# A change to a kernel

A Trainium2 kernel in raw Bass. Each change is traced through the code before it is run; then its result is given, and at the end why.

## The inputs

From the reference program:

~~~python
D_MODEL = 1024
BATCH = 1
SEQ = 128
DEPTH = 2
DEC_BATCH = 1
DEC_SEQ = 1024
PAST_LEN = 128
GRID_W = 64
N_EVEN = (DEPTH + 1) // 2
N_ODD = DEPTH // 2
ATT_WIDTH = D_MODEL // 2
POOL_WIDTH = D_MODEL - ATT_WIDTH
ATT_HEADS = 4
ATT_DH = ATT_WIDTH // (2 * ATT_HEADS)
ATT_DV = 2 * ATT_DH
Q_BLOCK = 128
ROPE_BASE = 10000.0
POOL_WINDOWS = (2, 4, 8, 16)
POOL_GROUP = POOL_WIDTH // len(POOL_WINDOWS)
GLA_HEADS = 4
GLA_DK_TOTAL = D_MODEL // 2
GLA_DV_TOTAL = D_MODEL
GLA_DK = GLA_DK_TOTAL // GLA_HEADS
GLA_DV = GLA_DV_TOTAL // GLA_HEADS
GATE_RANK = 16
GATE_TEMP = 16.0
CHUNK = 64
ODD_IN = 2 * GLA_DK_TOTAL + 2 * GLA_DV_TOTAL + 2 * GATE_RANK
FFN_HIDDEN = ((8 * D_MODEL + 3 * 256 - 1) // (3 * 256)) * 256
EPS = 1e-6
kernel_name = "hybrid_diffattn_pool_gla_prefix_dit_step"
F32 = jnp.float32
_drawn_inputs = setup_inputs
def setup_inputs(seed: int = 0) -> dict:
    key = jax.random.key(seed)
    ks = jax.random.split(key, 32)
    def nrm(k, shape, scale):
        return jax.random.normal(k, shape, F32) * scale
    D = D_MODEL
    return {
        "x_prompt": nrm(ks[0], (BATCH, SEQ, D), 1.0),
        "x_sample": nrm(ks[1], (DEC_BATCH, DEC_SEQ, D), 1.0),
        "c": nrm(ks[2], (DEC_BATCH, D), 1.0),
        "cache_attn_k": nrm(ks[3], (DEC_BATCH, N_EVEN, PAST_LEN, ATT_HEADS, 2, ATT_DH), 1.0),
        "cache_attn_v": nrm(ks[4], (DEC_BATCH, N_EVEN, PAST_LEN, ATT_HEADS, ATT_DV), 1.0),
        "state_gla": nrm(ks[5], (DEC_BATCH, N_ODD, 2, GLA_HEADS, GLA_DK, GLA_DV), 0.5),
        "c_ctx": nrm(ks[6], (D,), 1.0),
        "norm1_g": 1.0 + nrm(ks[7], (DEPTH, D), 0.05),
        "norm2_g": 1.0 + nrm(ks[8], (DEPTH, D), 0.05),
        "w_mod": nrm(ks[9], (DEPTH, D, 6 * D), 0.5 * D ** -0.5),
        "b_mod": nrm(ks[10], (DEPTH, 6 * D), 0.02),
        "w_in_even": nrm(ks[11], (N_EVEN, D, 3 * ATT_WIDTH + POOL_WIDTH), D ** -0.5),
        "lam_params": nrm(ks[12], (N_EVEN, 4, ATT_DH), 0.1),
        "subln_g": 1.0 + nrm(ks[13], (N_EVEN, ATT_WIDTH), 0.05),
        "w_pool": nrm(ks[14], (N_EVEN, len(POOL_WINDOWS), POOL_GROUP, POOL_GROUP), POOL_GROUP ** -0.5),
        "pool_scale": 1.0 + nrm(ks[15], (N_EVEN, POOL_WIDTH), 0.1),
        "w_out_even": nrm(ks[16], (N_EVEN, D, D), D ** -0.5),
        "w_in_odd": nrm(ks[17], (N_ODD, D, ODD_IN), D ** -0.5),
        "w_gate_up": nrm(ks[18], (N_ODD, 2, GATE_RANK, GLA_DK_TOTAL), GATE_RANK ** -0.5),
        "b_gate": nrm(ks[19], (N_ODD, 2, GLA_DK_TOTAL), 0.1),
        "gla_norm_g": 1.0 + nrm(ks[20], (N_ODD, GLA_DV_TOTAL), 0.05),
        "w_out_odd": nrm(ks[21], (N_ODD, GLA_DV_TOTAL, D), GLA_DV_TOTAL ** -0.5),
        "w_ffn_in": nrm(ks[22], (DEPTH, D, 2 * FFN_HIDDEN), D ** -0.5),
        "w_ffn_out": nrm(ks[23], (DEPTH, FFN_HIDDEN, D), FFN_HIDDEN ** -0.5),
        "final_g": 1.0 + nrm(ks[24], (D,), 0.05),
    }
def setup_inputs(seed=0):
    import zlib
    import numpy as np
    out = dict(_drawn_inputs(seed))
    spreads = {}
    factors = {'cache_attn_k': 5.096,
     'cache_attn_v': 4.338,
     'state_gla': 8.0,
     'lam_params': 3.79,
     'subln_g': 3.496,
     'pool_scale': 2.696,
     'gla_norm_g': 5.919,
     'norm2_g': 2.883}
    for name, (base, spread) in spreads.items():
        noise = np.random.default_rng([zlib.crc32(name.encode()), seed]).standard_normal(out[name].shape)
        drawn = base * np.exp(spread * noise) if base else spread * noise
        out[name] = jnp.asarray(drawn.astype(out[name].dtype))
    for name, factor in factors.items():
        out[name] = (out[name] * factor).astype(out[name].dtype)
    return out
~~~

## The kernel

This version passes the check below. Parts that the changes do not touch are left out, as marked.

~~~python
from contextlib import ExitStack
import concourse.bass as bass
from concourse import mybir
F32 = mybir.dt.float32
F32R = mybir.dt.float32r
U32 = mybir.dt.uint32
ALU = mybir.AluOpType
ACT = mybir.ActivationFunctionType
AX_X = mybir.AxisListType.X
P = 128
D = 1024
KT = D // P
CTX = 128
LAT = 1024
T = CTX + LAT
NC = 3
CW = T // NC
EPS = 1e-6
HEADS = 4
# ... lines 20 to 26 left out
NT = T // P
# ... lines 28 to 31 left out
PADW = PAD + CTX + 2 * PAD + LAT + PAD
# ... lines 33 to 43 left out
def build(nc, inp, out):
# ... lines 45 to 74 left out
    neglam = const("neglam", [P, 1])
# ... lines 76 to 93 left out
    CK0 = (END - 4 * HEADS * CTX) // 64 * 64
    ck = at("ck", [P, HEADS, CTX], F32, CK0)
# ... lines 96 to 104 left out
        def sem(name):
            semaphores.append(nc.alloc_semaphore(f"s{k}_{name}"))
            return semaphores[-1]
# ... lines 108 to 113 left out
    pieces = [[(slice(0, CTX), 0), (slice(CTX, CW), 1)]] + [[(cs[c], 1)] for c in range(1, NC)]
    def scale_columns(dve, n):
        kind = (SCALE1, SCALE2)[n % 2]
        dve.scalar_tensor_tensor(out=amod[:, n], in0=mod[:, n // 2, kind * KT:(kind + 1) * KT, :], scalar=1.0,
                                 in1=gnorm[:, n].unsqueeze(2).broadcast_to([P, KT, 2]), op0=ALU.add, op1=ALU.mult)
    mod_flat = mod[:].rearrange("p l m v -> p (l m) v")
    bmod_flat = bmod[:].rearrange("p l m -> p (l m)")
    class ModulationBeside:
        def __init__(self, sem, k, ps, offset, small, m0, tiles, scales=(), junk=None):
            self.m0, self.tiles, self.scales = m0, tiles, scales
# ... lines 124 to 143 left out
        def multiply(self, dve, n):
# ... lines 145 to 154 left out
            if n % 4 == 3:
                group = slice(self.m0 + n - 3, self.m0 + n + 1)
                dve.wait_ge(self.wmt_used, 2 * n + 2)
                dve.tensor_tensor(mod_flat[:, group], self.acc[:], bmod_flat[:, group].unsqueeze(2).broadcast_to([P, 4, 2]),
                                  ALU.add).then_inc(self.mod_taken, 1)
        def finish(self, dve):
            if self.scales:
                dve.wait_ge(self.mod_taken, self.tiles // 4)
            for n in self.scales:
# ... lines 164 to 168 left out
    class Seam:
        def __init__(self, sem, k, tag, offset, order, n, layer=None, shift=None, direct=0):
# ... lines 171 to 175 left out
            self.squared, self.summed, self.averaged = sem("squared"), sem("summed"), sem("averaged")
# ... lines 177 to 187 left out
        def square(self, act, ft, c):
# ... lines 189 to 192 left out
            act.activation(dst, x[:, ft, cs[c]], ACT.Square).then_inc(self.squared, 1)
        def total(self, pool, ft, c):
# ... lines 195 to 197 left out
            pool.wait_ge(self.squared, e + 1)
            if a:
                pool.wait_ge(self.summed, a)
            pool.tensor_tensor(self.stat[:, c], self.stat[:, c], self.sq[a % 2][:], ALU.add).then_inc(self.summed, 1)
        def mean(self, pe, c, bank):
# ... lines 203 to 205 left out
            for v in direct:
                e, a = self.place[v]
                pe.wait_ge(self.squared, e + 1)
# ... lines 209 to 233 left out
        def low_part(self, dve, c, kk):
            dve.wait_ge(self.high, KT * c + kk + 1)
            for cols, v in pieces[c]:
                last = dve.scalar_tensor_tensor(out=hl[:, kk, cols], in0=hl_f32[:, kk, cols],
                                                scalar=mod[:, self.layer, self.shift * KT + kk, v:v + 1],
                                                in1=hh[:, kk, cols].bitcast(F32), op0=ALU.add, op1=ALU.subtract)
# ... lines 240 to 253 left out
    class FirstGlaHead:
# ... lines 255 to 265 left out
        def load(self, sp):
            for dst, j, done in ((self.q_t, 6, self.sums_in), (self.qk, 0, self.qk_in)):
                sp.dma_start(dst[:], gla_dram[j:j + 2].rearrange("m p t -> p m t")).then_inc(done, 16)
# ... lines 269 to 290 left out
    class OddProjection:
# ... lines 292 to 344 left out
        def sync(self, sp):
# ... lines 346 to 351 left out
            def store(p):
                h, kind = divmod(p, 3)
                for j in range(2):
                    if kind == self.QK:
                        sp.wait_ge(self.copied, self.COPIES * h + (2 * NC if h == 0 else NC * (j + 1)))
                    elif kind == self.V:
# ... lines 358 to 551 left out
        def vector(self, dve):
            def gate_sums(h):
# ... lines 554 to 560 left out
                dve.tensor_tensor_scan(self.decay_sum[:, 0], self.scan_mask[:], self.z[:, 0], 0.0, ALU.mult,
                                       ALU.add).then_inc(self.scanned, 1)
                dve.tensor_tensor_scan(self.decay_sum[:, 1, ::-1], self.scan_mask[:], self.z[:, 1, ::-1], 0.0, ALU.mult,
                                       ALU.add).then_inc(self.scanned, 1)
# ... lines 565 to 581 left out
            for p in range(1, self.PAIRS):
# ... lines 583 to 589 left out
                elif kind == self.V:
                    for j in range(2):
                        dve.wait_ge(self.tile_out[j], 16 * p)
                    for g, tiles in enumerate(self.GROUPS):
# ... lines 594 to 598 left out
                        elif g == 2:
# ... lines 600 to 614 left out
            def sem(what):
                semaphores.append(nc.alloc_semaphore(f"{name}_{what}"))
                return semaphores[-1]
# ... lines 618 to 639 left out
    class LastHead:
# ... lines 641 to 644 left out
        def __init__(self, o_tok, esum, ss, rinv, oscale, half):
            self.o_tok, self.esum, self.ss, self.rinv, self.oscale, self.half = o_tok, esum, ss, rinv, oscale, half
            self.blocks = (range(0, 4), range(4, 8), range(8, 9))
        def begin(self, sem, ps):
            self.ps = ps
            self.inverted, self.scale_step, self.normed = sem("inverted"), sem("scale_step"), sem("normed")
# ... lines 651 to 655 left out
        def scales(self, pool):
            pool.wait_ge(self.inverted, 1)
            pool.tensor_tensor(self.oscale, self.ss, self.rinv, ALU.mult).then_inc(self.scale_step, 1)
            pool.wait_ge(self.scale_step, 1)
            pool.tensor_tensor(self.oscale, self.oscale, self.rinv, ALU.mult).then_inc(self.scale_step, 1)
            pool.wait_ge(self.scale_step, 2)
            pool.tensor_scalar(self.oscale, self.oscale, 1.0 / P, EPS, ALU.mult, ALU.add).then_inc(self.scale_step, 1)
            pool.wait_ge(self.scale_step, 3)
            pool.tensor_tensor(self.oscale, self.oscale, self.half, ALU.pow).then_inc(self.scale_step, 1)
            pool.wait_ge(self.scale_step, 4)
            pool.tensor_tensor(self.oscale, self.oscale, self.rinv, ALU.mult).then_inc(self.scale_step, 1)
        def normalise(self, dve):
            dve.reciprocal(self.rinv, self.esum).then_inc(self.inverted, 1)
            dve.wait_ge(self.scale_step, 5)
            dve.tensor_tensor(self.o_tok[:], self.o_tok[:], self.oscale.unsqueeze(2).broadcast_to([P, NT, P]),
                              ALU.mult).then_inc(self.normed, 1)
        def turn(self, pe, b):
            if b == 0:
                pe.wait_ge(self.normed, 1)
            elif b == 2:
# ... lines 676 to 688 left out
        def vector(self, dve, mods):
            self.normalise(dve)
# ... lines 691 to 698 left out
    class LastGlaHead:
# ... lines 700 to 704 left out
        def __init__(self, o_tok, ss, rstd, half):
            self.o_tok, self.ss, self.rstd, self.half = o_tok, ss, rstd, half
# ... lines 707 to 714 left out
        def scales(self, pool):
            pool.tensor_scalar(self.rstd, self.ss, DK_SCALE * DK_SCALE / (2 * P), EPS, ALU.mult, ALU.add).then_inc(self.rooted, 1)
            pool.wait_ge(self.rooted, 1)
            pool.tensor_tensor(self.rstd, self.rstd, self.half, ALU.pow).then_inc(self.rooted, 1)
            pool.wait_ge(self.rooted, 2)
            pool.tensor_scalar(self.rstd, self.rstd, DK_SCALE, None, ALU.mult).then_inc(self.rooted, 1)
        def turn(self, pe, b):
# ... lines 722 to 724 left out
            elif b >= 2:
# ... lines 726 to 756 left out
    def trunk(layer, weights, residual, in_hi, in_lo, first_mod, MODS, scales=(), odd=None, result=None, pending=None):
        s, sem, ps, k = stage()
        N = FFN_PAIRS
        LAST = KT - 2
        with s:
# ... lines 762 to 782 left out
            mods = ModulationBeside(sem, k, None, W0 + 14 * WB, o + 4 * WB, first_mod, MODS, scales, junk=W0 + (10 if weights.over_raw_in else 2) * WB)
# ... lines 784 to 1074 left out
            def _(pool):
# ... lines 1076 to 1101 left out
                if pending is not None:
                    pending.scales(pool)
# ... lines 1104 to 1143 left out
            def _(pe):
# ... lines 1145 to 1181 left out
                def hidden(i, n, beside=(), order=blocks):
# ... lines 1183 to 1185 left out
                    elif n < 4:
                        wait(pe, hid_done, i, 6, (-1, -1, 0)[n - 1])
                    elif n < 7:
                        wait(pe, silu_done, i, 6, n - 3)
                    elif n < 10:
                        wait(pe, hid_done, i, 6, n - 6)
                    elif n == 11 and order is last_blocks:
# ... lines 1193 to 1287 left out
            def _(dve):
                def evict(m, c):
                    dve.wait_ge(multiplied, place[m, c] + 1)
                    dve.wait_ge(x_in[m // 2], 16)
                    for cols, v in pieces[c]:
                        loc = slice(cols.start - c * CW, cols.stop - c * CW)
                        last = dve.scalar_tensor_tensor(out=x[:, m, cols], in0=bank_at(m, c)[:, loc],
                                                        scalar=mod[:, layer, GATE1 * KT + m, v:v + 1], in1=x[:, m, cols],
                                                        op0=ALU.mult, op1=ALU.add)
# ... lines 1297 to 1301 left out
                def add_into(ft, c, bank):
                    for cols, v in pieces[c]:
                        loc = slice(cols.start - c * CW, cols.stop - c * CW)
                        last = dve.scalar_tensor_tensor(
                            out=x[:, ft, cols], in0=ps[:, bank, loc],
                            scalar=mod[:, layer, GATE2 * KT + ft, v:v + 1], in1=x[:, ft, cols],
                            op0=ALU.mult, op1=ALU.add)
                    last.then_inc(added, 1)
                def add(i, e):
# ... lines 1311 to 1319 left out
                def weight_sums(i):
# ... lines 1321 to 1323 left out
                    dve.tensor_tensor(s[0], a21, a22, ALU.add).then_inc(wsum, 1)
# ... lines 1325 to 1329 left out
                def hidden_sum(i, f, a, b, op):
                    if f == 1:
                        wait(dve, hid_done, i, 6, 5 if isinstance(i, int) and i == 0 else 3)
                    elif f == 4:
# ... lines 1334 to 1350 left out
                def late_factors(i):
                    hidden_sum(i, 4, hid[:, 1, 2], hid[:, 0, 2], ALU.subtract)
                    hidden_sum(i, 2, fac_raw[4][:], hid[:, 0, 1], ALU.add)
# ... lines 1354 to 1356 left out
                def portions(i, counts):
                    a = 0
                    for n, count in enumerate(counts):
                        for e in range(a, a + count):
                            add(i - 1, e)
# ... lines 1362 to 1441 left out
    def attention(qkvu, w_off, weights):
        s, sem, ps, k = stage()
        KALL = T + CTX
        UN = NT
        UNITS = HEADS * UN
        KB = NT
        with s:
# ... lines 1449 to 1458 left out
            prob = [[at(f"prob{k}_{a}{r}", [P, T], F32, o + (2 * a + r) * 4 * T) for r in range(2)] for a in range(2)]
# ... lines 1460 to 1463 left out
            esum = at(f"esum{k}", [P, 2, 2, UN], F32, o + 512)
            ss = at(f"ss{k}", [P, 2, UN], F32, o + 672)
            rinv = at(f"rinv{k}", [P, 2, UN], F32, o + 768)
            oscale = at(f"oscale{k}", [P, 2, UN], F32, o + 864)
            nmax = at(f"nmax{k}", [P, 2, 2], F32, o + 960)
            rs1 = at(f"rs1{k}", [P, 2], F32, o + 992)
            w1 = at(f"w1{k}", [P, 2], F32, o + 1024)
            half = at(f"half{k}", [P, UN], F32, o + 1056)
            assert o + 1120 <= CK0, (o + 1120, CK0)
            q_hi, q_lo, k_hi, k_lo = [], [], [], []
            for r, b in enumerate((set0, set1)):
                q_hi.append(at(f"q_hi{k}_{r}", [P, T], F32R, b))
                q_lo.append(at(f"q_lo{k}_{r}", [P, T], F32R, b + 4 * T))
                k_hi.append(at(f"k_hi{k}_{r}", [P, KALL], F32R, b + 8 * T))
                k_lo.append(at(f"k_lo{k}_{r}", [P, KALL], F32R, b + 8 * T + 4 * KALL))
            v_tok = [at(f"v_tok{k}_0", [P, NT, P], F32, set0 + 8 * T + 8 * KALL),
                     at(f"v_tok{k}_1", [P, NT, P], F32, QK0 + Q0 * 4 * T)]
            o_tok = [at(f"o_tok{k}_{h}", [P, UN, P], F32, QK0 + (V0 + h) * 4 * T) for h in range(HEADS)]
            o_out_tile = [K0 + 1, K0 + 2, K0 + 3, Q0 + 3]
            cos = at(f"cos{k}", [P, LAT], F32, O_OFF[3])
            sin = at(f"sin{k}", [P, LAT], F32, O_OFF[3] + 4 * LAT)
            trig_in, cv_in, wp_in, stored = sem("trig_in"), sem("cv_in"), sem("wp_in"), sem("stored")
            rot_q_in, rot_k_in = sem("rot_q_in"), sem("rot_k_in")
            signed, rope_part, roped = sem("signed"), sem("rope_part"), sem("roped")
# ... lines 1488 to 1493 stand in the diff
            inverted, final_step, normed = sem("inverted"), sem("final_step"), sem("normed")
            o_high, o_low, p_high, p_low = sem("o_high"), sem("o_low"), sem("p_high"), sem("p_low")
            halved = sem("halved")
            lat = slice(CTX, T)
            q_of = lambda h: qkvu[:, Q0 + h]
            k_of = lambda h: qkvu[:, K0 + h]
            rounds = lambda n: [range(0, 1)] if n % UN == 0 else [range(0, 4), range(4, 8), range(8, 9)]
            turns = [0]
            for n in range(UNITS):
# ... lines 1503 to 1509 stand in the diff
            for h in range(HEADS):
                for r in range(3):
# ... lines 1512 to 1518 stand in the diff
            side_at = {v: sides[n + 1] for n, v in side.items()}
            def need(eng, semaphore, n):
                if n > 0:
                    eng.wait_ge(semaphore, n)
            block = s.enter_context(nc.Block())
            @block.sync
            def _(sp):
                def turn_heads(src, dst, done):
                    for b in range(8):
                        to, of = slice(16 * b, 16 * b + 16), slice(16 * (b ^ 1), 16 * (b ^ 1) + 16)
                        sp.dma_start(dst[to, :], src[of, lat]).then_inc(done, 16)
                for t in (K0, V0):
                    name = "new_k" if t == K0 else "new_v"
                    sp.dma_start(out[name].rearrange("h p t -> p h t"), qkvu[:, t:t + HEADS, 0:CTX]).then_inc(stored, 16)
                for dst, src in ((cos, inp["c_cos"]), (sin, inp["c_sin"])):
                    sp.dma_start(dst[:], src).then_inc(trig_in, 16)
                sp.dma_start(cv[:], inp["cache_v"]).then_inc(cv_in, 16)
                sp.dma_start(wp[:], inp["w_pool"]).then_inc(wp_in, 16)
                for h in range(1, HEADS):
                    need(sp, roped, 2 * h - 3)
                    turn_heads(q_of(h), turned_q, rot_q_in)
                    need(sp, roped, 2 * h - 2)
                    turn_heads(k_of(h), turned_k, rot_k_in)
                sp.wait_ge(roped, 2 * (HEADS - 1))
                weights.load(sp, 0)
                weights.load(sp, 1)
                sp.wait_ge(stored, 32)
            @block.vector
            def _(dve):
                def rope_times(h, n):
                    src = (q_of, k_of)[n](h)
                    dve.wait_ge((rot_q_in, rot_k_in)[n], 128 * h)
                    if n == 0:
                        dve.tensor_scalar(src[:, 0:CTX], src[:, 0:CTX], DH ** -0.5, None, ALU.mult)
                    dve.scalar_tensor_tensor(out=src[:, lat], in0=src[:, lat], scalar=(DH ** -0.5, 1.0)[n], in1=cos[:],
                                             op0=ALU.mult, op1=ALU.mult).then_inc(rope_part, 1)
                def rope_turned(h, n):
                    t = (turned_q, turned_k)[n]
                    dve.scalar_tensor_tensor(out=t[:], in0=t[:], scalar=(DH ** -0.5, 1.0)[n], in1=sin[:],
                                             op0=ALU.mult, op1=ALU.mult).then_inc(rope_part, 1)
                def rope_sum(h, n):
# ... lines 1560 to 1574 stand in the diff
                    dve.wait_ge(scored, n + 1)
                    for a in range(2):
                        src = ps[:, 3 * a, 0:CTX] if n % UN == 0 else ps[:, 3 * a:3 * a + 3, 0:CW]
                        axis = AX_X if n % UN == 0 else mybir.AxisListType.XY
                        dve.tensor_reduce(nmax[:, n % 2, a:a + 1], src, axis, ALU.max, negate=True).then_inc(maxed, 1)
                def take_o(n):
                    h, u = n // UN, n % UN
                    if n == 0:
                        dve.wait_ge(stored, 32)
                    dve.wait_ge(pv_done, n + 1)
                    dve.tensor_copy(o_tok[h][:, u], ps[:, 7, 0:P]).then_inc(o_taken, 1)
                def side_out_of_psum(n):
                    what, a, b = side[n]
                    dve.wait_ge(side_done, sides[n + 1])
                    if what == "value":
                        blocks = BLOCKS[b]
                        if a == 1:
                            dve.wait_ge(qk_low, 1)
                        need(dve, pv_done, UN * (a - 1))
                        dve.tensor_copy(v_tok[a % 2][:, blocks.start:blocks.stop],
                                        ps[:, 6, 0:P * len(blocks)].rearrange("p (b n) -> p b n", n=P)).then_inc(side_out, 1)
                    elif what == "output":
                        blocks = BLOCKS[b]
                        cols = slice(P * blocks.start, P * blocks.stop)
                        dve.wait_ge(qk_low, 2 * a + 4)
                        dve.tensor_scalar(qkvu[:, o_out_tile[a], cols], ps[:, 6, 0:P * len(blocks)], subg[:, a:a + 1], None,
                                          ALU.mult).then_inc(side_out, 1)
                    else:
                        dve.tensor_scalar(qkvu[:, U0 + a, cs[b]], ps[:, 6, 0:CW], pscale[:, a:a + 1], None,
                                          ALU.mult).then_inc(side_out, 1)
                dve.wait_ge(qk_high, 1)
                dve.tensor_tensor(q_lo[0][:], q_of(0), q_hi[0][:].bitcast(F32), ALU.subtract).then_inc(qk_low, 1)
                dve.wait_ge(qk_high, 2)
                dve.tensor_tensor(k_lo[0][:, T:KALL], ck[:, 0], k_hi[0][:, T:KALL].bitcast(F32), ALU.subtract)
                dve.tensor_tensor(k_lo[0][:, 0:T], k_of(0), k_hi[0][:, 0:T].bitcast(F32), ALU.subtract).then_inc(qk_low, 1)
                steps = {1: (rope_times, 0), 2: (rope_turned, 0), 3: (rope_sum, 0),
                         4: (rope_times, 1), 5: (rope_turned, 1), 6: (rope_sum, 1)}
# ... lines 1612 to 1621 stand in the diff
                    if n in side:
                        side_out_of_psum(n)
                    if n == 0:
                        dve.wait_ge(trig_in, 32)
                        dve.tensor_scalar(sin[:], sin[:], sgn[:, 0:1], None, ALU.mult).then_inc(signed, 1)
                        dve.wait_ge(signed, 1)
                    if u in steps and h + 1 < HEADS:
                        step, which = steps[u]
                        step(h + 1, which)
            @block.scalar
            def _(act):
                def out_of_psum(n):
                    for r, blocks in enumerate(rounds(n)):
                        act.wait_ge(turned, turns[n] + r + 1)
                        if r == 0:
                            need(act, pv_done, n - 1)
                            if n == 0:
                                act.wait_ge(stored, 32)
                        act.activation(at_blk[n % 2][:, blocks.start:blocks.stop],
                                       ps[:, 7 if r == 1 else 6, 0:P * len(blocks)].rearrange("p (b n) -> p b n", n=P),
                                       ACT.Copy).then_inc(at_out, 1)
                def square(n):
                    h, u = n // UN, n % UN
                    act.wait_ge(o_taken, n + 1)
                    need(act, squared, n)
                    if u == 0 and h >= 2:
                        act.wait_ge(final_step, 5 * (h - 1))
                    act.activation(junk[:], o_tok[h][:, u], ACT.Square, accum_out=ss[:, h % 2, u:u + 1]).then_inc(squared, 1)
                def exps(n):
                    h, u, r = n // UN, n % UN, n % 2
                    if u == 0 and h >= 2:
                        act.wait_ge(final_step, 5 * (h - 1))
                    for a in range(2):
                        act.wait_ge(maxed, 2 * n + a + 1)
                        dst, src = prob[a][r], ps[:, 3 * a:3 * a + 3, 0:CW]
                        if u == 0:
                            act.activation(dst[:, 0:CTX], ps[:, 3 * a, 0:CTX], ACT.Exp, bias=nmax[:, r, a:a + 1],
                                           accum_out=esum[:, h % 2, a, u:u + 1]).then_inc(exped, 1)
                        else:
                            act.activation(dst[:].rearrange("p (b n) -> p b n", b=NC), src, ACT.Exp, bias=nmax[:, r, a:a + 1],
                                           accum_out=esum[:, h % 2, a, u:u + 1]).then_inc(exped, 1)
                def q_high(h):
                    need(act, roped, 2 * h - 1 if h else 0)
                    need(act, scored, UN * (h - 1))
# ... lines 1666 to 1670 left out
                def mixed_high(g):
                    act.wait_ge(side_out, side_at[("mix", g, NC - 1)])
                    act.wait_ge(pv_done, UN * (HEADS - 1))
                    act.activation(p_hi[g][:], qkvu[:, U0 + g], ACT.Copy).then_inc(p_high, 1)
                def output_high(h):
                    act.wait_ge(side_out, side_at[("output", h, 2)])
# ... lines 1677 to 1683 left out
                for n in range(UNITS + 3):
                    h, u = n // UN, n % UN
                    if 2 <= n < UNITS + 2:
                        out_of_psum(n - 2)
                    if n >= 3:
                        square(n - 3)
                    if n < UNITS:
                        if u == 4 and h + 1 < HEADS:
                            q_high(h + 1)
                        if u == 7 and h + 1 < HEADS:
                            k_high(h + 1)
                        if u == 8 and h >= 1:
                            output_high(h - 1)
                        if h == HEADS - 1 and 2 <= u <= 5:
                            mixed_high(u - 2)
                        exps(n)
                    if n == UNITS:
                        act.wait_ge(scored, UNITS)
                        weights.cast(act, 0)
            @block.gpsimd
            def _(pool):
                def q_low(h):
                    pool.wait_ge(qk_high, 2 * h + 1)
                    need(pool, scored, UN * (h - 1))
                    pool.tensor_tensor(q_lo[h % 2][:], q_of(h), q_hi[h % 2][:].bitcast(F32), ALU.subtract).then_inc(qk_low, 1)
                def k_low(h):
                    pool.wait_ge(qk_high, 2 * h + 2)
# ... lines 1711 to 1729 stand in the diff
                                       ALU.mult).then_inc(normed, 1)
                def output_low(h):
                    pool.wait_ge(o_high, h + 1)
                    pool.tensor_tensor(o_lo[h][:], qkvu[:, o_out_tile[h]], o_hi[h][:].bitcast(F32), ALU.subtract).then_inc(o_low, 1)
# ... lines 1734 to 1753 stand in the diff
                def scores(n):
                    h, u = n // UN, n % UN
                    q = slice(u * P, (u + 1) * P)
                    keys = [slice(0, CTX)] if u == 0 else [slice(CTX + c * CW, CTX + (c + 1) * CW) for c in range(NC)]
                    qh, ql, kh, kl = q_hi[h % 2], q_lo[h % 2], k_hi[h % 2], k_lo[h % 2]
                    if u == 0:
                        pe.wait_ge(qk_low, 2 * h + 2)
                    need(pe, exped, 2 * n)
                    if n == 1:
                        pe.wait_ge(side_out, 1)
                    for c, cols in enumerate(keys):
                        for step, (a_q, a_k) in enumerate(((qh, kh), (qh, kl), (ql, kh))):
                            for a in range(2):
                                rows = slice(a * DH, (a + 1) * DH)
                                mm = pe.matmul(ps[:, 3 * a + c, 0:cols.stop - cols.start], a_q[rows, q], a_k[rows, cols],
                                               start=step == 0, stop=step == 2)
                    mm.then_inc(scored, 1)
                def turning(n, r):
# ... lines 1772 to 1777 stand in the diff
                def values(n):
                    h, u = n // UN, n % UN
                    v = v_tok[h % 2]
                    if u == 0:
                        pe.wait_ge(at_out, turns[n] + 1)
                        if h == 0:
                            pe.wait_ge(cv_in, 16)
                        pe.wait_ge(side_out, side_at[("value", h, 2)] if h else len(BLOCKS))
                        pe.matmul(ps[:, 7, 0:P], at_blk[n % 2][:, 0], v[:, 0], start=True, stop=True).then_inc(pv_done, 1)
                        return
                    pe.wait_ge(at_out, turns[n] + 2)
                    for b in range(KB):
                        if b == KB - 1:
                            pe.wait_ge(at_out, turns[n] + 3)
                        mm = pe.matmul(ps[:, 7, 0:P], at_blk[n % 2][:, b], cv[:, h] if b == KB - 1 else v[:, b + 1],
                                       start=b == 0, stop=b == KB - 1)
                    mm.then_inc(pv_done, 1)
                def aside(n):
                    what, a, b = side[n]
                    if what == "mix":
                        pe.wait_ge(wp_in, 16)
                        mm = pe.matmul(ps[:, 6, 0:CW], wp[:, a], qkvu[:, U0 + a, cs[b]], start=True, stop=True)
                    else:
                        src = qkvu[:, V0 + a] if what == "value" else o_tok[a][:].rearrange("p u n -> p (u n)")
                        if what == "output":
# ... lines 1803 to 1810 left out
                for n in range(UNITS + 2):
                    if n < UNITS:
                        scores(n)
                    m, j = n - 2, n - 1
                    if m >= 0:
                        pe.wait_ge(at_out, turns[m] + 1)
                        if m % UN:
# ... lines 1818 to 1821 left out
                    if n in side:
                        need(pe, at_out, turns[m + 1] if m >= 0 else 0)
                        aside(n)
                    if 0 <= j < UNITS:
                        need(pe, at_out, turns[m + 1] if m >= 0 else 0)
                        need(pe, side_out, sides[min(n, UNITS - 1) + 1])
                        turning(j, 0)
                        if j % UN:
# ... lines 1830 to 1832 left out
            return LastHead(o_tok[last], esum[:, last % 2, 0], ss[:, last % 2], rinv[:, last % 2], oscale[:, last % 2], half[:])
    def opening(w_dram, result, w_off):
        s, sem, ps, k = stage()
# ... lines 1836 to 1838 left out
        with s:
# ... lines 1840 to 1867 left out
            squared, summed, averaged, logged, rooted = (sem("squared"), sem("summed"), sem("averaged"), sem("logged"),
# ... lines 1869 to 1884 left out
            lat = slice(CTX, T)
            block = s.enter_context(nc.Block())
            @block.sync
            def _(sp):
# ... lines 1889 to 1912 left out
                for p in range(PAIRS):
# ... lines 1914 to 1925 left out
                    elif p == 3:
                        turn_head(0)
                    elif p == 5:
# ... lines 1929 to 1933 left out
            def _(act):
                def cast(m):
# ... lines 1936 to 1938 left out
                    elif m >= 4:
# ... lines 1940 to 1952 left out
                for g in range(GROUPS):
# ... lines 1954 to 1956 left out
                    act.activation(even[:], x[:, 2 * g], ACT.Square).then_inc(squared, 1)
# ... lines 1958 to 1964 left out
                for kk in range(KT):
                    act.wait_ge(scaled, kk + 1)
                    for cols, v in ((slice(0, CTX), 0), (slice(CTX, T), 1)):
# ... lines 1968 to 1980 left out
            def _(pool):
                pool.memset(silu_pad[:], 0.0).then_inc(cleared, 1)
                pool.memset(ones[:], 1.0).then_inc(cleared, 1)
                pool.memset(eps[:], EPS).then_inc(cleared, 1)
# ... lines 1985 to 1988 left out
                seqs = ((slice(0, CTX), PAD), (slice(CTX, T), PAD + CTX + 2 * PAD))
                step = 0
                def then(ins):
                    nonlocal step
                    step += 1
                    ins.then_inc(pool_step, 1)
                    pool.wait_ge(pool_step, step)
# ... lines 1996 to 2001 left out
                def double(g, b):
                    src, dst, n = win[0 if b == 0 else 1 + (b - 1) % 2], win[1 + b % 2], PADW + 1 - (2 << b)
                    then(pool.tensor_tensor(dst[:, 0:n], src[:, 0:n], src[:, 1 << b:n + (1 << b)], ALU.add))
                def average(g):
# ... lines 2006 to 2009 left out
                    for cols, at_col in seqs:
                        first, m = at_col - w // 2, cols.stop - cols.start
                        for side, c0 in ((0, first), (1, first + m - PAD)):
                            then(pool.tensor_tensor(src[:, c0:c0 + PAD], src[:, c0:c0 + PAD], edge[:, g, side], ALU.mult))
# ... lines 2014 to 2028 left out
            def _(pe):
                def modulation_rows(g):
# ... lines 2031 to 2035 left out
                    for half in range(2):
                        for q in range(4):
                            kk = 4 * half + q
                            mm = pe.matmul(ps[32 * q:32 * q + 32, 6, 0:GW].rearrange("p (m n) -> p m n", m=4), silu_pad[:, kk],
                                           wm[g % 2][:, :, kk], start=half == 0, stop=half == 1, skip_group_check=True)
# ... lines 2041 to 2087 left out
            def _(dve):
                def total(g):
# ... lines 2090 to 2093 left out
                    dve.wait_ge(squared, g + 1)
                    dve.wait_ge(own_squared, g + 1)
                    dve.tensor_tensor(odd[g % 2][:], odd[g % 2][:], even[:], ALU.add).then_inc(summed, 1)
                def modulation_of(g):
                    dve.wait_ge(mod_done, g + 1)
                    tiles = slice(2 * g, 2 * g + 2)
                    dve.tensor_tensor(kinds(mod[:, 0, 0:2 * KT])[:, :, tiles],
                                      ps[:, 7, 8 * g:8 * g + 8].rearrange("p (a m v) -> p a m v", a=2, v=2),
                                      bmod[:, 0, 0:2 * KT].rearrange("p (a m) -> p a m", a=2)[:, :, tiles].unsqueeze(3).broadcast_to([P, 2, 2, 2]),
                                      ALU.add).then_inc(modulated, 1)
                    dve.wait_ge(modulated, 2 * g + 1)
                    dve.scalar_tensor_tensor(out=amod[:, 0, tiles], in0=mod[:, 0, SCALE1 * KT + 2 * g:SCALE1 * KT + 2 * g + 2], scalar=1.0,
                                             in1=gnorm[:, 0, tiles].unsqueeze(2).broadcast_to([P, 2, 2]), op0=ALU.add,
# ... lines 2107 to 2119 left out
                def scale(kk):
                    for cols, v in ((slice(0, CTX), 0), (slice(CTX, T), 1)):
# ... lines 2122 to 2124 left out
                def low_part(kk):
                    dve.wait_ge(high, kk + 1)
                    for cols, v in ((slice(0, CTX), 0), (slice(CTX, T), 1)):
                        last = dve.scalar_tensor_tensor(out=hl[:, kk, cols], in0=hl_f32[:, kk, cols],
                                                        scalar=mod[:, 0, SHIFT1 * KT + kk, v:v + 1], in1=hh[:, kk, cols].bitcast(F32),
                                                        op0=ALU.add, op1=ALU.subtract)
                    last.then_inc(low, 1)
                def rope(n):
# ... lines 2133 to 2137 left out
                    if n == 0:
                        dve.tensor_scalar(src[:, 0:CTX], src[:, 0:CTX], scale, None, ALU.mult)
# ... lines 2140 to 2145 left out
                    dve.tensor_tensor(src[:, lat], src[:, lat], turned[:], ALU.add).then_inc(roped, 1)
# ... lines 2147 to 2150 left out
                dve.tensor_reduce(sgn[:], rot_t[:], AX_X, ALU.add, negate=True)
                dve.tensor_reduce(pick[:], ident[:].rearrange("p (q n) -> p n q", n=32)[:, 0:2], AX_X, ALU.add).then_inc(picked, 1)
# ... lines 2153 to 2171 left out
                dve.tensor_reduce(lamw[:, 0:2], lamp[:, 0:3:2], AX_X, ALU.add).then_inc(lam_step, 1)
                dve.tensor_scalar(subg[:], subg[:], 1.0 - LAM_INIT, None, ALU.mult)
                for p in range(PAIRS):
# ... lines 2175 to 2178 left out
                    if p == 0:
# ... lines 2180 to 2182 left out
                        dve.tensor_scalar(neglam[:], lamw[:, 4:5], -LAM_INIT, None, ALU.add)
                mods.finish(dve)
    def gla(weights, first_head):
        s, sem, ps, k = stage()
# ... lines 2187 to 2190 left out
        with s:
# ... lines 2192 to 2206 left out
            ss = [at(f"ss{k}_{r}", [P, NT], F32, o + 64 * r) for r in range(2)]
            rstd = at(f"rstd{k}", [P, NT], F32, o + 128)
            half = at(f"half{k}", [P, NT], F32, o + 192)
# ... lines 2210 to 2220 left out
            o_done, o_out, squared, rooted, normed = sem("o_done"), sem("o_out"), sem("squared"), sem("rooted"), sem("normed")
# ... lines 2222 to 2261 left out
            for h in range(HEADS):
                for n in range(KVS + 1):
                    for what, r in beside[n]:
                        if what in "ak" and h + 1 < HEADS:
                            line.append((what, h + 1, r))
                        elif what == "o" and h >= 1:
# ... lines 2268 to 2320 left out
            def _(act):
# ... lines 2322 to 2346 left out
                def out_of_psum(h, t):
# ... lines 2348 to 2353 left out
                    act.activation(dst, src, ACT.Square, accum_out=ss[h % 2][:, t:t + 1]).then_inc(squared, 1)
                    act.wait_ge(squared, n + 1)
                    act.activation(dst, src, ACT.Copy).then_inc(o_out, 1)
                def normalise(h):
                    act.wait_ge(rooted, 4 * h + 4)
                    act.wait_ge(o_out, NT * (h + 1))
                    for t in range(NT):
                        act.activation(o_tok[h % 2][:, t], o_tok[h % 2][:, t], ACT.Copy, scale=rstd[:, t:t + 1]).then_inc(normed, 1)
# ... lines 2362 to 2366 left out
                for h in range(HEADS):
# ... lines 2368 to 2373 left out
                    if h >= 1:
                        normalise(h - 1)
                    for n in range(KVS + 1):
                        for what, r in beside[n]:
                            if what == "k" and h + 1 < HEADS:
                                keys_out(h + 1, r)
                            elif what == "out":
                                out_of_psum(h, r)
                            elif what == "o" and h >= 1 and r % len(BLOCKS) == len(BLOCKS) - 1:
                                split_high(h - 1, r // len(BLOCKS))
            @block.gpsimd
            def _(pool):
# ... lines 2386 to 2395 left out
                def root(h):
                    n = 4 * h
                    pool.wait_ge(squared, NT * (h + 1))
                    need(pool, normed, NT * h)
                    pool.tensor_scalar(rstd[:], ss[h % 2][:], DK_SCALE * DK_SCALE / OC, EPS, ALU.mult, ALU.add).then_inc(rooted, 1)
                    pool.wait_ge(rooted, n + 1)
                    pool.tensor_tensor(rstd[:], rstd[:], half[:], ALU.pow).then_inc(rooted, 1)
# ... lines 2403 to 2408 left out
                pool.memset(half[:], -0.5)
# ... lines 2410 to 2425 left out
            def _(dve):
# ... lines 2427 to 2443 left out
                def step(h, n):
                    dve.wait_ge(kv_done, KVS * h + n + 1)
                    for d, src, chunk, dst, before in updates[n]:
# ... lines 2447 to 2449 left out
                        elif h >= 1:
# ... lines 2451 to 2453 left out
                        else:
# ... lines 2455 to 2458 left out
                            dve.scalar_tensor_tensor(out=state[d][:, dst], in0=state[d][:, src],
                                                     scalar=decay[h % 2][:, d, chunk:chunk + 1], in1=kv,
                                                     op0=ALU.mult, op1=ALU.add).then_inc(stepped, 1)
# ... lines 2462 to 2472 left out
                dve.tensor_tensor(mask_gla[:, 0], mask_gla[:, 0], a_t[1][:, 0], ALU.add).then_inc(masked, 1)
# ... lines 2474 to 2477 left out
                for h in range(HEADS):
                    need(dve, decayed, 2 * h)
                    for n in range(KVS + 1):
                        if n < KVS:
                            step(h, n)
                        if n in (4, 6) and h + 1 < HEADS:
                            queries(h + 1, n // 2 - 2)
                        for what, r in beside[n]:
                            if what == "a" and h + 1 < HEADS:
                                scores_out(h + 1, r)
                            elif what == "o" and h >= 1:
                                finish(h - 1, r)
            @block.tensor
            def _(pe):
# ... lines 2492 to 2550 left out
                for h in range(HEADS):
                    for n in range(KVS + 1):
                        if n < KVS:
                            products(h, n)
                        for what, r in beside[n]:
                            if what == "a" and h + 1 < HEADS:
                                scores(h + 1, r)
                            elif what == "k" and h + 1 < HEADS:
                                turn_keys(h + 1, r)
                            elif what == "o" and h >= 1:
                                turn_outputs(h - 1, r)
                            elif what == "out":
                                outputs(h, r)
            last = (HEADS - 1) % 2
            return LastGlaHead(o_tok[last], ss[last][:], rstd[:], half[:])
# ... lines 2566 to 2581 left out
def layout(a):
# ... lines 2583 to 2626 left out
    r["cache_k"] = a["cache_attn_k"][0, 0].reshape(CTX, HEADS, P).transpose(2, 1, 0)
# ... lines 2628 to 2654 left out
_OUTS = {"y": (P, KT, T), "new_k": (HEADS, P, CTX), "new_v": (HEADS, P, CTX), "new_state": (2, HEADS, P, 2 * P)}
def kernel(**inputs):
# ... lines 2657 to 2669 left out
    new_k = got["out_new_k_dram"].transpose(2, 0, 1).reshape(1, 1, CTX, HEADS, 2, DH)
    new_v = got["out_new_v_dram"].transpose(2, 0, 1).reshape(1, 1, CTX, HEADS, P)
    state = got["out_new_state_dram"].reshape(1, 1, 2, HEADS, P, 2 * P)
    return (y[None, :CTX], y[None, CTX:], new_k, new_v, state)
~~~

## The check

Each version is built for the chip and then run in the instruction-level simulator with its race detector on. The run must end, and the outputs must be finite and agree with the reference within bounds. A version can fail by a data race, a semaphore race, a deadlock, NaN or inf, wrong values, a read of memory that it has not written, or a refusal by the build. The simulator fills memory that was never written with NaN and refuses most reads of bytes that still belong to an earlier tile. The race detector takes semaphore waits and drains, with what follows from them, as order. Queue order serves between TensorE's matmuls and transposes, except in the row-tile case below; on another engine it does not order a compute instruction's write after an earlier compute instruction's read, whatever the distance. It also counts as data races, when nothing orders them, two engines on one PSUM bank and 32-partition quadrant, reads included; two matmuls from different row tiles of one tiling mode into one bank and quadrant; and two Pool instructions in which different Q7 cores both read or both write the same 16 partitions, the cores being counted from each operand's start partition. A wait on an engine's compute instruction covers its earlier compute instructions. Most reads of SBUF or PSUM bytes last written under another tensor's name are refused, padding included.

## Change 1, to the kernel above

~~~diff
--- before.py
+++ after.py
@@ -1488,6 +1488,8 @@
             qk_high, qk_low = sem("qk_high"), sem("qk_low")
             scored, maxed, exped = sem("scored"), sem("maxed"), sem("exped")
             weighed, combined = sem("weighed"), sem("combined")
+            weighed_rest, combined_rest = sem("weighed_rest"), sem("combined_rest")
+            SPLIT = 4 * P
             turned, at_out = sem("turned"), sem("at_out")
             pv_done, o_taken, squared = sem("pv_done"), sem("o_taken"), sem("squared")
             side_done, side_out = sem("side_done"), sem("side_out")
@@ -1503,7 +1505,7 @@
                 turns.append(turns[-1] + len(rounds(n)))
             side = {}
             mixes = [(g, c) for g in range(HEADS) for c in range(NC)]
-            mix_units = [(0, u) for u in range(4, 9)] + [(1, 7), (1, 8), (2, 7), (2, 8), (3, 1), (3, 2), (3, 3)]
+            mix_units = [(0, u) for u in range(4, 9)] + [(1, 4), (1, 8), (2, 4), (2, 8), (3, 1), (3, 2), (3, 3)]
             for (h, u), m in zip(mix_units, mixes):
                 side[h * UN + u] = ("mix",) + m
             BLOCKS = (range(0, 4), range(4, 8), range(8, 9))
@@ -1512,7 +1514,7 @@
                     if h + 1 < HEADS:
                         side[h * UN + 1 + r] = ("value", h + 1, r)
                     if h >= 1:
-                        side[h * UN + 4 + r] = ("output", h - 1, r)
+                        side[h * UN + 5 + r] = ("output", h - 1, r)
             sides = [len(BLOCKS)]
             for n in range(UNITS):
                 sides.append(sides[-1] + (n in side))
@@ -1560,15 +1562,17 @@
                     src, t = (q_of, k_of)[n](h), (turned_q, turned_k)[n]
                     dve.wait_ge(rope_part, 4 * (h - 1) + 2 * n + 2)
                     dve.tensor_tensor(src[:, lat], src[:, lat], t[:], ALU.add).then_inc(roped, 1)
-                def combine(n):
+                def weigh(n):
                     h, u, r = n // UN, n % UN, n % 2
-                    w = CTX if u == 0 else T
                     dve.wait_ge(exped, 2 * n + 2)
                     dve.reciprocal(rs1[:, r:r + 1], esum[:, h % 2, 1, u:u + 1]).then_inc(weighed, 1)
                     dve.wait_ge(weighed, 2 * n + 1)
-                    dve.scalar_tensor_tensor(out=w1[:, r:r + 1], in0=rs1[:, r:r + 1], scalar=esum[:, h % 2, 0, u:u + 1],
-                                             in1=neglam[:], op0=ALU.mult, op1=ALU.mult).then_inc(weighed, 1)
+                    if n >= 3:
+                        dve.wait_ge(combined_rest, n - 2 - (n - 2) // UN)
+                    dve.tensor_scalar(w1[:, r:r + 1], rs1[:, r:r + 1], esum[:, h % 2, 0, u:u + 1], neglam[:],
+                                      ALU.mult, ALU.mult).then_inc(weighed, 1)
                     dve.wait_ge(weighed, 2 * n + 2)
+                    w = CTX if u == 0 else SPLIT
                     dve.scalar_tensor_tensor(out=prob[0][r][:, 0:w], in0=prob[1][r][:, 0:w], scalar=w1[:, r:r + 1],
                                              in1=prob[0][r][:, 0:w], op0=ALU.mult, op1=ALU.add).then_inc(combined, 1)
                 def minus_max(n):
@@ -1612,10 +1616,10 @@
                 for n in range(UNITS + 2):
                     h, u = n // UN, n % UN
                     if 1 <= n <= UNITS:
-                        combine(n - 1)
+                        weigh(n - 1)
                     if n < UNITS:
                         minus_max(n)
-                    if n >= 2:
+                    if n >= 3:
                         take_o(n - 2)
                     if u == 2 and h >= 1:
                         dve.reciprocal(rinv[:, (h - 1) % 2], esum[:, (h - 1) % 2, 0]).then_inc(inverted, 1)
@@ -1711,19 +1715,21 @@
                     pool.tensor_tensor(k_lo[h % 2][:, T:KALL], ck[:, h], k_hi[h % 2][:, T:KALL].bitcast(F32), ALU.subtract)
                     pool.tensor_tensor(k_lo[h % 2][:, 0:T], k_of(h), k_hi[h % 2][:, 0:T].bitcast(F32),
                                        ALU.subtract).then_inc(qk_low, 1)
-                def scales(h):
+                def scales(h, steps):
                     r, n = h % 2, 5 * h
-                    pool.wait_ge(squared, UN * (h + 1))
-                    pool.wait_ge(inverted, h + 1)
-                    pool.tensor_tensor(oscale[:, r], ss[:, r], rinv[:, r], ALU.mult).then_inc(final_step, 1)
-                    pool.wait_ge(final_step, n + 1)
-                    pool.tensor_tensor(oscale[:, r], oscale[:, r], rinv[:, r], ALU.mult).then_inc(final_step, 1)
-                    pool.wait_ge(final_step, n + 2)
-                    pool.tensor_scalar(oscale[:, r], oscale[:, r], 1.0 / P, EPS, ALU.mult, ALU.add).then_inc(final_step, 1)
-                    pool.wait_ge(final_step, n + 3)
-                    pool.tensor_tensor(oscale[:, r], oscale[:, r], half[:], ALU.pow).then_inc(final_step, 1)
-                    pool.wait_ge(final_step, n + 4)
-                    pool.tensor_tensor(oscale[:, r], oscale[:, r], rinv[:, r], ALU.mult).then_inc(final_step, 1)
+                    for step in steps:
+                        if step == 0:
+                            pool.wait_ge(squared, UN * (h + 1))
+                            pool.wait_ge(inverted, h + 1)
+                            pool.tensor_tensor(oscale[:, r], ss[:, r], rinv[:, r], ALU.mult).then_inc(final_step, 1)
+                            continue
+                        pool.wait_ge(final_step, n + step)
+                        if step == 2:
+                            pool.tensor_scalar(oscale[:, r], oscale[:, r], 1.0 / P, EPS, ALU.mult, ALU.add).then_inc(final_step, 1)
+                        elif step == 3:
+                            pool.tensor_tensor(oscale[:, r], oscale[:, r], half[:], ALU.pow).then_inc(final_step, 1)
+                        else:
+                            pool.tensor_tensor(oscale[:, r], oscale[:, r], rinv[:, r], ALU.mult).then_inc(final_step, 1)
                 def normalise(h):
                     pool.wait_ge(final_step, 5 * h + 5)
                     pool.tensor_tensor(o_tok[h][:], o_tok[h][:], oscale[:, h % 2].unsqueeze(2).broadcast_to([P, UN, P]),
@@ -1734,20 +1740,36 @@
                 def mixed_low(g):
                     pool.wait_ge(p_high, g + 1)
                     pool.tensor_tensor(p_lo[g][:], qkvu[:, U0 + g], p_hi[g][:].bitcast(F32), ALU.subtract).then_inc(p_low, 1)
+                def combine_rest(n):
+                    r, done = n % 2, n - 1 - n // UN
+                    if n % UN == 0:
+                        return
+                    pool.wait_ge(combined, n + 1)
+                    pool.tensor_scalar(prob[1][r][:, SPLIT:T], prob[1][r][:, SPLIT:T], w1[:, r:r + 1], None,
+                                       ALU.mult).then_inc(weighed_rest, 1)
+                    pool.wait_ge(weighed_rest, done + 1)
+                    pool.tensor_tensor(prob[0][r][:, SPLIT:T], prob[0][r][:, SPLIT:T], prob[1][r][:, SPLIT:T],
+                                       ALU.add).then_inc(combined_rest, 1)
                 pool.memset(half[:], -0.5).then_inc(halved, 1)
                 pool.wait_ge(halved, 1)
-                for h in range(HEADS):
-                    if h >= 1:
-                        scales(h - 1)
-                        normalise(h - 1)
-                    if h + 1 < HEADS:
+                for n in range(1, UNITS + 1):
+                    h, u = n // UN, n % UN
+                    combine_rest(n - 1)
+                    if h >= 1 and h < HEADS:
+                        if u == 3:
+                            scales(h - 1, range(3))
+                        elif u == 4:
+                            scales(h - 1, range(3, 5))
+                            normalise(h - 1)
+                    if h == HEADS - 1 and 5 <= u:
+                        mixed_low(u - 5)
+                    if h + 1 < HEADS and u == 5:
                         q_low(h + 1)
+                    if h + 1 < HEADS and u == 8:
                         k_low(h + 1)
-                    else:
-                        for g in range(HEADS):
-                            mixed_low(g)
-                    if h >= 1:
-                        output_low(h - 1)
+                    if h >= 2 and u == 0:
+                        output_low(h - 2)
+                output_low(HEADS - 2)
                 weights.split(pool, 0)
             @block.tensor
             def _(pe):
@@ -1772,6 +1794,8 @@
                     blocks = rounds(n)[r]
                     if r == 0:
                         pe.wait_ge(combined, n + 1)
+                    elif r == 1:
+                        pe.wait_ge(combined_rest, n - n // UN)
                     for j, b in enumerate(blocks):
                         mm = pe.transpose(ps[:, 7 if r == 1 else 6, j * P:(j + 1) * P], prob[0][n % 2][:, b * P:(b + 1) * P], ident[:])
                     mm.then_inc(turned, 1)
~~~

### Trace

1. The diff, hunk by hunk:
- Semaphores: adds `weighed_rest`, `combined_rest` and `SPLIT = 4 * P` (512).
- Side schedule: mixes move from (1,7), (2,7) to (1,4), (2,4).
- Outputs move from units 4–6 to units 5–7 of a head.
- `combine` becomes `weigh`: `w1` by `tensor_scalar`, and the combine covers only columns 0:512 (0:128 at u = 0).
- DVE loop: `combine(n - 1)` becomes `weigh(n - 1)`, and the guard on `take_o(n - 2)` goes from `n >= 2` to `n >= 3`. It touches `o_tok`, bank 7 and `o_taken`.
- Pool `scales(h, steps)`: the five steps on `oscale` can be split.
- Pool `combine_rest` and a new loop over units, with `q_low`, `k_low`, `mixed_low`, `output_low` re-placed.
- PE `turning`: round 1 waits on `combined_rest`.

2. Do the side slots collide? With UN = 9, head 0 has values at 1–3 and mixes at 4–8. Heads 1 and 2 have values at 1–3, a mix at 4, outputs at 5–7 and a mix at 8. Head 3 has mixes at 1–3 and outputs at 5–7. Mixes total 5+2+2+3 = 12 and no key is written twice, so the table is sound.

3. Is the new `w1` instruction legal? `tensor_scalar(w1, rs1, esum[...], neglam)` has two [P,1] pointer scalars, both fp32. The Trainium skill's Vector engine page requires two such scalars to share a dtype, which they do. `neglam` and `esum` have the same writers as before; `rs1` is awaited by `weighed >= 2n+1`.

4. Can `w1` slot r be overwritten while Pool still reads it? The wait is `combined_rest >= n - 2 - (n - 2) // UN`. `combine_rest` skips u = 0. For n = 3 the value is 1, which is unit 1. For n = 12 it is 10 - 1 = 9: units 1–8 and 10, nine completions. For n = 35 it is 33 - 3 = 30, right for units up to 33. At n = 2 the earlier user of slot 0 is unit 0, which has no rest. The count closes.

5. Pool's own count: `done = n - 1 - n // UN`. At n = 1, done = 0, wait 1. At n = 10, done = 8, wait 9 after the eight rests of head 0. At n = 35, done = 31, wait 32. PE waits `n - n // UN`: 1 at unit 1, 9 at unit 10, 32 at unit 35. Round 1 covers blocks 4–7, columns 512 up; round 0 covers 0–3, which DVE combined. Round 2 follows on the same PE queue after the same wait.

6. Does ACT's `exps(n)` overwrite `prob` under Pool or PE? ACT runs `out_of_psum(n - 2)` first, waiting `turned` for every round of unit n-2. That completion follows PE's wait on `combined_rest`, hence Pool's reads and writes. Closed for both slots.

7. Pool placement. `scales(h - 1, range(3))` at u = 3 waits `squared >= 9h`. Under a full set of `take_o` calls the ninth square of the preceding head runs on ACT at u = 2 of the present one, and `inverted` comes from DVE at u = 2. Steps 3 and 4 follow at u = 4, then `normalise`, then the output side at u = 5. Each step waits on the previous `final_step`. That chain depends on `squared`, which depends on `o_taken`.

8. `output_low(h - 2)` runs at n = 18, 27 and 36, giving heads 0, 1, 2. After the loop `output_low(HEADS - 2)` is again head 2. Is the repeat harmful? It writes the same bytes from the same sources, and `o_low` reaches 4. No printed line inside the attention block waits on `o_low`; lines elsewhere are left out. This looks redundant rather than wrong on what is printed.

9. Now the `take_o` guard. The loop is `for n in range(UNITS + 2)`, n = 0..37, and the only call is `if n >= 3: take_o(n - 2)`. Trips:
- n = 2: no call. Before the change this was `take_o(0)`.
- n = 3: `take_o(1)`.
- n = 20: `take_o(18)`.
- n = 37: `take_o(35)`.

So units 1..35 are taken, 35 increments of `o_taken`, and unit 0 never. The lines around the loop in the vector function are all printed, and none makes up the call. `if n == 0: dve.wait_ge(stored, 32)` inside `take_o` becomes dead too.

10. Who waits on `o_taken`? ACT's `square(n)`: `act.wait_ge(o_taken, n + 1)`, called as `square(n - 3)` for n up to 38, so through unit 35. The last call needs 36. The highest value the semaphore can reach is 35, since each `take_o` increments once. The final `square(35)` therefore never starts, and the Activation queue never ends. This alone is a hang on every schedule that gets so far.

11. Is the hang met sooner? Bank 7 holds `values(n)` until `take_o(n)` copies it, and PE's next bank 7 write is `turning(n + 1, 1)` or, at u = 0, `values(n + 1)`. Before the change those writes needed an order after DVE's read. The indirect chain through ACT falls short: in ACT's queue `out_of_psum(k)` follows only `square(k - 2)`, which covers `take_o(k - 2)`, not `take_o(k - 1)`; and PE's `side_out` wait covers DVE's copy only on trips with a side job. So a PE wait on `o_taken` is to be expected in lines 1818–1821 or 1830–1832, which are left out. If it is there, at j = 1 PE needs one increment before it writes bank 7 again. The first increment now comes from `take_o(1)`, which waits `pv_done >= 2`, and `values(1)` comes later on PE. PE waits on DVE and DVE on PE: a cycle near the start.

12. If no such PE wait exists, what does ACT see first? `square(0)` needs `o_taken >= 1`, which `take_o(1)` supplies. It would then read `o_tok[0][:, 0]`, which nothing wrote under that name: the bytes belong to the V0 tile of `qkvu`. That would be a refused read ahead of the final hang. With the PE wait in place, `o_taken` stays 0 and that read is never reached.

13. Other places, briefly. `mixed_low(u - 5)` at u = 5..8 of head 3 follows `p_high` from ACT at u = 2..5. `q_low` at u = 5 and `k_low` at u = 8 follow ACT's casts at u = 4 and u = 7. Nothing there precedes step 11.

14. Weighing. The split arithmetic, counts and side slots hold. The fault is the lost `take_o(0)`. The printed lines alone leave `square(35)` one short of 36, certain on every schedule. Bank 7's reuse makes an earlier PE/DVE cycle likely. The competing ending is the refused read of `o_tok[0][:, 0]`, possible only if PE does not wait on `o_taken`. The forecast is a deadlock, near units 1 and 2 of the first head.

Verdict before the run: it deadlocks (chance of passing: 2 in 100).

### Result

The version deadlocked.

~~~text
DeadlockException: Deadlock detected!
simulate(): machine quiescent with 28 timeline(s) still parked — deadlock:
  core 0 I-2343: parked on SemWait { wait: SyncWait { sync_type: semaphore, id: 112, ant_name: Some("s2_roped"), wait_mode: sem_ge_imm, wait_value: Some(1), wait_reg: None }, receive_overhead_ns: 0 }
  core 0 I-2430: parked on SemWait { wait: SyncWait { sync_type: semaphore, id: 115, ant_name: Some("s2_scored"), wait_mode: sem_ge_imm, wait_value: Some(4), wait_reg: None }, receive_overhead_ns: 7 }
  core 0 I-2962: parked on SemWait { wait: SyncWait { sync_type: semaphore, id: 122, ant_name: Some("s2_turned"), wait_mode: sem_ge_imm, wait_value: Some(3), wait_reg: None }, receive_overhead_ns: 8 }
  core 0 I-3485: parked on SemWait { wait: SyncWait { sync_type: semaphore, id: 119, ant_name: Some("s2_combined"), wait_mode: sem_ge_imm, wait_value: Some(4), wait_reg: None }, receive_overhead_ns: 35 }
[cut]
~~~

## Trying a fix

Steps 9 to 11 found it: `take_o(0)` is lost. `s2_turned` 3 is `out_of_psum(1)`, round 1; `s2_scored` 4 is `minus_max(3)`, before `take_o(1)`. The message is cut; PE's wait is likely the left-out one on `o_taken`. The guard must admit n = 2.

~~~diff
--- before.py
+++ after.py
@@ -1620,5 +1620,5 @@
                     if n < UNITS:
                         minus_max(n)
-                    if n >= 3:
+                    if n >= 2:
                         take_o(n - 2)
                     if u == 2 and h >= 1:
~~~

With `n >= 2`, units 0 to 35 are taken, `o_taken` reaches the 36 that `square(35)` needs, and `take_o(0)` waits only on `values(0)`, which PE issues before `turning(1, 1)`. The split, the Pool schedule and the side slots stay. The remaining risks are faults hidden so far: the later heads of that schedule, and the second `output_low(HEADS - 2)`, which rewrites the same bytes in queue order. Passing is likely. Chance of passing: 86 in 100.

The patched version failed with a data race.

~~~text
RaceCondition: Single-core race (core 0)
WRITE(o_lo_2_81) without proper synchronization with prior op WRITE(o_lo_2_81) which is Pool instruction #168, but this WRITE is only synchronized with Pool instructions through #166.
Prior Instruction I-3676 :  PL TensorTensor wait:S[s2_o_high]>=3 out=[dt.float32r@o_lo_2_81_set:[[1152, 128], [1, 1152]]] in=[dt.float32@qkvu_92_set+12672:[[18432, 128], [1, 1152]], dt.float32@o_hi_2_77_set:[[1152, 128], [1, 1152]]] op=AluOpType.subtract  update:S[s2_o_low]++1
Current Instruction I-3678 :  PL TensorTensor wait:S[s2_o_high]>=3 out=[dt.float32r@o_lo_2_81_set:[[1152, 128], [1, 1152]]] in=[dt.float32@qkvu_92_set+12672:[[18432, 128], [1, 1152]], dt.float32@o_hi_2_77_set:[[1152, 128], [1, 1152]]] op=AluOpType.subtract  update:S[s2_o_low]++1
~~~

### A second try, on top of the first

The first fault is gone: the deadlock no longer shows, and a data race that it hid now does. The two Pool instructions, I-3676 and I-3678, are the same `output_low(2)`: both wait `s2_o_high` >= 3 and write `o_lo_2_81`. The loop `range(1, UNITS + 1)` ends at n = 36, where h = 4 and u = 0, so `if h >= 2 and u == 0` already calls `output_low(2)`. The change's line `output_low(HEADS - 2)` after the loop calls it again. Step 8 saw the repeat and called it redundant; but the `o_high` wait was already met and orders nothing between the two writes, and the first try's forecast wrongly trusted queue order. A repair has to leave one call. Dropping the one after the loop keeps the loop's schedule, and `o_low` ends at 3, as before the change.

~~~diff
--- before.py
+++ after.py
@@ -1770,5 +1770,4 @@
                     if h >= 2 and u == 0:
                         output_low(h - 2)
-                output_low(HEADS - 2)
                 weights.split(pool, 0)
             @block.tensor
~~~

Calls at n = 18, 27 and 36 write `o_lo` for heads 0, 1 and 2 once each, so the reported pair of writes no longer exists. `o_low` reaches 3, the total before the change, so a left-out wait written for that total is still met. The race lay at the end of Pool's loop, so most of the block had already run. What remains is a later race around `weights.split` or a value fault; passing is likely. Chance of passing: 90 in 100.

The patched version passed the check.

The pass confirms both edits together: the restored `take_o(0)`, and one `output_low` call per head for heads 0 to 2. They cure both faults and keep the change's split. The left-out `o_taken` wait stays a guess, the first forecast's place of `values(0)` before `turning(1, 1)` rests on left-out PE lines too, and the patched version was not run on a chip. In the first forecast, "waits only on `values(0)`" is false: `take_o(0)` also waits `stored` >= 32. In the second try, "A repair has to leave one call" is too strict: a Pool wait for `o_low` >= 3 between the two calls would also have ordered the reported pair of writes.

## Why change 1 failed

The first rule comes from the code: a wait needs an increment that some engine can still issue. Before the change `if n >= 2:` called `take_o` for units 0 to 35, giving both the copy out of bank 7 and the count that `square(n)` awaits. These are real semaphore waits; the Trainium skill's debugging page names unsatisfiable waits as a cause of hangs, so a chip would hang too.

The second rule is the check's: a write needs waits or a drain that order it after an earlier write of the same bytes by another instruction of its own Pool queue. A wait that was already met before the first write supplies no such order. Before the change, Pool's loop over heads called `output_low(h - 1)` once for each h from 1 to 3, so no head's `o_lo` was written twice. The repeat computes the same values from the same sources, so either order leaves the same bytes; it is the missing order that the check refuses.

The trace in hindsight. The forecast of a deadlock was right. Steps 9 and 10 decided it: 35 calls of `take_o` against a last wait of 36. Step 11 found the early cycle, resting on left-out PE lines for the `o_taken` wait. The message fits that guess but does not print PE's park. DVE stops one wait sooner than the `pv_done` wait that step 11 cites, at `scored` 4.

Step 8 asked the right question and answered it wrongly. It counted the repeated `output_low(HEADS - 2)` but judged it "redundant rather than wrong" from the values and from who waits on `o_low`. It did not ask what orders the second write after the first, and the check refused exactly that pair once the deadlock was gone.

Step 12's refused read was never met. The patched version bears out the split counts of steps 4 and 5 in the simulator only.

To carry over. When a software-pipelined loop's guard changes, list the first and last index it calls and compare the increments with each consumer's waits; then check whether the next increment sits behind a wait on the starved engine. Where a call is repeated, ask what orders its second write after the first, even if the bytes are the same.
